# A change to a kernel

A Trainium2 kernel in raw Bass. Each change is traced through the code before it is run; then its result is given, and at the end why.

## The inputs

From the reference program:

~~~python
D_MODEL = 1024
BATCH = 1
SEQ = 256
DEPTH = 2
SSM_GROUPS = 32
SSM_GROUP_CH = 16
SSM_WIDTH = SSM_GROUPS * SSM_GROUP_CH
SSM_STATE = 64
DT_MIN = 0.001
DT_MAX = 0.1
N_HEADS = 8
HEAD_DIM = 64
ATTN_WIDTH = N_HEADS * HEAD_DIM
MOBA_BLOCK = 256
MOBA_TOPK = 3
Q_BLOCK = 128
ROPE_THETA = 10000.0
D_IN = SSM_WIDTH + 3 * ATTN_WIDTH + 2 * D_MODEL
N_GROUPS = 4
EXPERTS_PER_GROUP = 8
N_EXPERTS = N_GROUPS * EXPERTS_PER_GROUP
EXPERT_TOPK = 2
D_EXPERT = 512
EXPERT_ROWS = 256
NORM_EPS = 1e-6
kernel_name = "hybrid_s5_moba_hmoe_trunk"
~~~

The reference program's inputs, by name, type and shape:

~~~text
x: float32 [1, 256, 1024]
norm1_g: float32 [2, 1024]
w_in: float32 [2, 1024, 4096]
ssm_a_re: float32 [2, 32, 64]
ssm_a_im: float32 [2, 32, 64]
ssm_log_dt: float32 [2, 32]
ssm_b_re: float32 [2, 32, 64, 16]
ssm_b_im: float32 [2, 32, 64, 16]
ssm_c_re: float32 [2, 32, 16, 64]
ssm_c_im: float32 [2, 32, 16, 64]
ssm_d: float32 [2, 512]
w_glu: float32 [2, 512, 2048]
q_norm_g: float32 [2, 64]
k_norm_g: float32 [2, 64]
w_attn: float32 [2, 512, 1024]
w_out: float32 [2, 1024, 1024]
norm2_g: float32 [2, 1024]
router_w_group: float32 [2, 1024, 4]
router_b_group: float32 [2, 4]
router_w_expert: float32 [2, 1024, 32]
router_b_expert: float32 [2, 32]
w_gate_up: float32 [2, 32, 1024, 1024]
w_down: float32 [2, 32, 512, 1024]
~~~

## The kernel

This version passes the check below. Parts that the changes do not touch are left out, as marked.

~~~python
import math
from contextlib import ExitStack
import numpy as np
import concourse.bass as bass
from concourse import mybir
F32 = mybir.dt.float32
I32 = mybir.dt.int32
U32 = mybir.dt.uint32
ALU = mybir.AluOpType
ACT = mybir.ActivationFunctionType
AX = mybir.AxisListType
P = 128
DEPTH = 2
D = 1024
SEQ = 256
NT = SEQ // P
# ... lines 17 to 19 left out
TILES = GROUPS * NSTATE // P
QUADS = TILES // 4
HALF = SEQ // 2
TW = HALF + 1
# ... lines 24 to 35 left out
EXTRA = SEQ // SLOTS
# ... lines 37 to 60 left out
def constants():
    c = np.zeros((P, N_CONST), np.float32)
    def put(name, value):
        a, b = CONST[name]
        c[:, a:b] = value
    row = np.arange(P)[:, None]
# ... lines 67 to 72 left out
    ang = np.arange(SEQ, dtype=np.float32)[:, None] * inv[None, :]
# ... lines 74 to 92 left out
class Counted:
    def __init__(self, start, per):
        self.start, self.per, self.n = start, per, 0
    def add(self):
        self.n += 1
    def value(self):
        return self.start + self.n
    def next(self):
        self.add()
        return self.value()
    def close(self):
        assert self.n == self.per, (self.n, self.per)
def trunk(nc, x, norm1_g, w_in, ssm_a_re, ssm_a_im, ssm_log_dt, ssm_b_re, ssm_b_im, ssm_c_re, ssm_c_im,
# ... lines 106 to 110 left out
    per, ahead = {}, {}
    def signal(name, times=1, start=0):
        sem = ctx.enter_context(nc.semaphore(name))
        per[sem.name], ahead[sem.name] = times, start
        return sem
    def at(sem, rnd, k):
        return rnd * per[sem.name] + k + ahead[sem.name]
    def counted(sem, rnd):
        return Counted(at(sem, rnd, 0), per[sem.name])
    ps = ctx.enter_context(nc.psum_tensor("ps", [P, 8, 512], F32))[:]
    xs = sb("xs", NT * D).rearrange("p (t d) -> p t d", t=NT)
    hT_all = sb("hT", KC * SEQ)
# ... lines 123 to 190 left out
    pre = a_(2048).rearrange("p (v i t) -> p v i t", v=4, i=4)
# ... lines 192 to 201 left out
    rms_inv = vtok_cols[:, 0:SEQ]
    exp_tmp = a_(128).rearrange("p (m n) -> p m n", m=4)
    one = a_(48).rearrange("p (m n) -> p m n", m=3)
# ... lines 205 to 219 left out
    b_lhs_cols = a_(2048)
    c_lhs_cols = a_(1536)
    cosT = a_(TILES * TW).rearrange("p (i t) -> p i t", i=TILES)
    sinT = a_(TILES * TW).rearrange("p (i t) -> p i t", i=TILES)
    edge = a_(32).rearrange("p (q r i) -> p q r i", q=QUADS, r=2)
    b_lhs = b_lhs_cols.rearrange("p (r o q s) -> p r o q s", r=2, o=2, q=QUADS)
    c_lhs = c_lhs_cols.rearrange("p (v q s) -> p v q s", v=3, q=QUADS)
    b_raw = b_lhs_cols[:, 0:512].rearrange("p (r i h) -> p r i h", r=2, i=TILES)
    c_raw = b_lhs_cols[:, 512:1024].rearrange("p (r q s) -> p r q s", r=2, q=QUADS)
    a_ = region(10 * SLOT + 3 * D)
    xT = xs.rearrange("p t (h c s) -> p t h c s", h=2, c=4)[:, :, 0]
    ybuf = xs.rearrange("p t (h n) -> p t h n", h=2)[:, :, 1]
    back = route_cols.rearrange("p (t s) -> p t s", t=NT)
    match = a_(256)
    pick = match
    backT = a_(256).rearrange("p (t s) -> p t s", t=NT)
    act_buf = rope_cols
    ffT = a_(512).rearrange("p (c s) -> p c s", c=4)
    x_rows = hT_all.rearrange("p (t k q) -> p t k q", t=NT, k=KC)
    x_cols = xs.rearrange("p t (q k) -> p t k q", k=KC)
    act_rows = ffT
    a_ = region(7 * SLOT)
    ov_sel = a_(OV_BLOCKS * NJ).rearrange("p (b j) -> p b j", b=OV_BLOCKS)
    ov_tmp = a_(OV_BLOCKS * NJ).rearrange("p (b j) -> p b j", b=OV_BLOCKS)
    ov_on, ov_cum, ov_v = a_(NJ), a_(NJ), a_(NJ)
    ov_at = a_(OV_BLOCKS)
    const_in, x_in = signal("const_in", 16), signal("x_in", 32)
    layer_in = signal("layer_in", 5 * 16)
    rows_in, setup_in, dt_in = signal("rows_in", 5 * 16), signal("setup_in", 6 * 16), signal("dt_in", 16)
    first_u = [signal(f"first_u{i}", 16) for i in range(2)]
    front_loads = [3, 3, 3, 2, 0, 0, 0, 0, 0, 1, 1]
    unit_loads = [UNITS // 2 + 3, UNITS + 2, UNITS + 1, UNITS, UNITS, UNITS - 1, UNITS - 1, UNITS - 1, UNITS - 2, UNITS // 2, 2]
    landed = [signal(f"landed{i}", 16 * (front_loads[i] + unit_loads[i])) for i in range(RING + 2)]
    tail_in = [signal(f"tail_in{n}", TRIO * 16) for n in range(7)]
    freed = signal("freed", 3)
    ov_landed = signal("ov_landed", 16 * 6 * OV_PAIRS)
    front_used = signal("front_used", FRONT_USES)
    unit_used = signal("unit_used", UNIT_STEPS, UNIT_STEPS)
    ov_used = signal("ov_used", 3 * OV_PAIRS, 1)
    stored = signal("stored", 64)
    act_order, std_ready, rstd_ready = signal("act_order"), signal("std_ready"), signal("rstd_ready", 2)
    x_turned, x_act, x_dve, router_ready = signal("x_turned", 4), signal("x_act", 3), signal("x_dve", 2), signal("router_ready")
    mid_std, mid_rstd = signal("mid_std", 2), signal("mid_rstd", 2)
    diag_ready, hT_mm, spread_mm, spread, hT_ready = signal("diag_ready", 2), signal("hT_mm", 4), signal("spread_mm"), signal("spread"), signal("hT_ready", 8)
    u_mm, uT_ready, k_mm = (signal(n) for n in ("u_mm", "uT_ready", "k_mm"))
    q_raw, k_raw, v_raw = (signal(n, 2) for n in ("q_raw", "k_raw", "v_raw"))
    rope_ready, qk_sq, qk_ss, qk_std = signal("rope_ready"), signal("qk_sq", 4), signal("qk_ss", 2), signal("qk_std", 2)
    qk_inv = signal("qk_inv", 2)
    q_roped, k_roped = signal("q_roped", 2), signal("k_roped", 2)
    qk_turned, qT_ready, kT_ready = signal("qk_turned", 2), signal("qT_ready", 2), signal("kT_ready", 2)
# ... lines 270 to 275 stand in the diff
    gate_mm, gate_out = signal("gate_mm", 6), signal("gate_out", 8)
    glu_mm, glu_tanh, glu_out = signal("glu_mm", 3), signal("glu_tanh", 4), signal("glu_out", 4)
    ya_mm, mixed = signal("ya_mm", 3), signal("mixed", 4)
    mixT_mm, mixT_act, mixT_dve = signal("mixT_mm", 4), signal("mixT_act", 2), signal("mixT_dve", 2)
    wo_done, x_mid, x_sum, x_new = signal("wo_done", 3), signal("x_mid", 4), signal("x_sum", 4), [signal(f"x_new{t}", 2) for t in range(NT)]
    vec_mm, vec_ready = signal("vec_mm"), signal("vec_ready")
    turn_ready, one_ready, turns_ready, tables_ready = signal("turn_ready"), signal("one_ready", 2), signal("turns_ready", 2), signal("tables_ready")
    sin_ready, half_ready = signal("sin_ready", 2), signal("half_ready", 2)
    f_ready, expanded = signal("f_ready"), signal("expanded", 4)
    bt_mm, ct_mm, b_ready, c_ready = signal("bt_mm"), signal("ct_mm"), signal("b_ready", 4), signal("c_ready", 3)
    logits_mm, group_max, group_exp, top_diff, top_exp = (signal(n, k) for n, k in (
        ("logits_mm", NT), ("group_max", 1), ("group_exp", 2), ("top_diff", 1), ("top_exp", 1)))
    assigned = signal("assigned", NT)
# ... lines 289 to 295 stand in the diff
        s = {}
        s["match"] = signal(prefix + "match", gathers)
        for n in ("gathered", "xT"):
            s[n] = signal(prefix + n, 2 * gathers)
        for n in ("back", "tanh", "silu", "h", "ffT_mm", "backT_mm", "ffT", "backT", "y0_mm", "y0", "y1"):
            s[n] = signal(prefix + n, pairs)
        return s
    main, over = pair_signals("m_", UNITS, UNITS), pair_signals("ov_", OV_PAIRS, OV_PAIRS + 2)
    Y_BANK = (2, 2, 2, 2, 2, 2, 2, 7)
    GATE_BANK = (0, 1, 0, 1, 0, 3, 3, 3)
    GLU_BANK = (4, 6, 4, 6)
    WO_BANK = (4, 6)
    LOGIT_BANK = (4, 0)
    def wide(ap, axis, shape):
        return ap.unsqueeze(axis).to_broadcast([P] + list(shape))
    win_d = w_in.rearrange("l (k p) n -> l p k n", p=P)
    wattn_d = w_attn.rearrange("l (k p) n -> l p k n", p=P)
    wglu_d = w_glu.rearrange("l (k p) n -> l p k n", p=P)
    wout_d = w_out.rearrange("l (k p) n -> l p k n", p=P)
    wgu_d = w_gate_up.rearrange("l e (p k) n -> (l e) p k n", p=P)
    wdn_d = w_down.rearrange("l e (p k) n -> (l e) p k n", p=P)
    U0, V0, GS, GA = 0, D, 2 * D, 3 * D
    def flat(ap):
        return ap.rearrange("o p c n -> (o p) c n")
    def expert_part(index, i):
        if i >= 2 * TRIO:
            return flat(wdn_d[bass.ds(index, 1)])
        return flat(wgu_d[bass.ds(index, 1), :, 4 * (i // TRIO):4 * (i // TRIO) + 4, :])
    block = ctx.enter_context(nc.Block())
    @block.sync
    def _(sp):
        sp.dma_start(const("ident"), consts[:, 0:P]).then_inc(x_in, 16)
        sp.dma_start(xs, x.rearrange("o (t p) d -> p (o t) d", p=P)).then_inc(x_in, 16)
        for l in range(DEPTH):
            one_layer = bass.ds(l, 1)
            def load_rows(i, w, k, c):
                sp.dma_start(wide_slot(i), flat(w[one_layer, :, k:k + 4, c:c + D])).then_inc(landed[i], 16)
            def load_glu(i, k):
                sp.dma_start(slot_cols(i).rearrange("p (k n) -> p k n", k=2),
                             flat(wglu_d[one_layer, :, k:k + 2, :])).then_inc(landed[i], 16)
            def load_layer(dst, src):
                sp.dma_start(dst, src).then_inc(layer_in, 16)
            def load_expert(i, index):
                sp.dma_start(wide_slot(i), expert_part(index, i)).then_inc(landed[i], 16)
            def load_setup(dst, src):
                sp.dma_start(dst, src).then_inc(setup_in, 16)
            if l:
                sp.wait_ge(unit_used, at(unit_used, l, -2))
            if l:
                load_rows(0, win_d, 0, U0)
# ... lines 346 to 405 left out
            for n, (part, a, b) in enumerate(((0, 0, 1), (0, 1, 2), (0, 2, 4), (1, 0, 2), (1, 2, 4))):
                if n in (0, 1, 3):
                    sp.wait_ge(freed, at(freed, l, (1, 2, 0, 3)[n]))
                else:
                    sp.wait_ge(unit_used, at(unit_used, l, part + 1))
# ... lines 411 to 413 left out
                for e, index in ((1, duo + 1 if part else second + 1), (0, duo if part else second), (2, second + 2)):
                    load_piece(TRIO * part + e, index, a, 3 if n == 2 and e == 1 else b, landed[TRIO * part + e])
# ... lines 416 to 422 left out
            for part in (1, 2):
                sp.wait_ge(unit_used, at(unit_used, l, 4 + part))
                sp.sem_inc(settled, 1)
                for e in range(2):
                    load_expert(TRIO * part + e, second + e)
            def load_unit(u, home):
                first = l * EXPERTS + (u - 1) * TRIO
                sp.dma_start(wide_slot(home), expert_part(first, 0)).then_inc(landed[home], 16)
                for part in range(3):
                    sp.wait_ge(unit_used, at(unit_used, l, u * 3 + (part - 2)))
                    sp.sem_inc(settled, 1)
                    for e in range(TRIO):
                        if part or e:
                            load_expert(TRIO * part + e, first + e)
# ... lines 437 to 444 left out
            most = sp.value_load(ov_flag[0:1, 0:1], min_val=0, max_val=SEQ)
            with sp.If(most > 0):
# ... lines 447 to 451 left out
                with sp.Fori(0, OV_PAIRS) as i:
                    sp.wait_ge(ov_used, at(ov_used, l, i * 3))
                    for e in range(2):
                        expert = sp.value_load(ov_ids[0:1, bass.ds(i * 2 + e, 1)], min_val=0, max_val=EXPERTS - 1)
                        for part in range(3):
                            slot = TRIO * part + e
# ... lines 458 to 467 left out
            for part in (1, 2):
                sp.wait_ge(unit_used, at(unit_used, l, 3 * (UNITS - 2) + part + 1))
                sp.sem_inc(settled, 1)
                for n, (a, b) in enumerate(((0, 2), (2, 3), (3, 4))):
                    if part == 2 and n == 2:
                        break
                    for e in range(TRIO):
                        load_piece(TRIO * part + e, last + e, a, b, tail_in[3 * part - 3 + n])
            for half in range(2):
                c = slice(512 * half, 512 * half + 512)
# ... lines 478 to 480 left out
        for half in range(2):
            c = slice(512 * half, 512 * half + 512)
# ... lines 483 to 487 left out
    def _(pe):
        def norm(n):
            for k in range(KC):
# ... lines 491 to 495 left out
                for t in range(NT):
                    mm = pe.transpose(ps[:, k // 2, (k % 2) * SEQ + t * P:(k % 2) * SEQ + (t + 1) * P],
# ... lines 498 to 521 left out
            mm.then_inc(ct_mm, 1)
        pe.sem_inc(unit_used, ahead[unit_used.name])
        pe.sem_inc(ov_used, ahead[ov_used.name])
        pe.wait_ge(x_in, 32)
        norm(0)
        setup_vectors(0)
        for l in range(DEPTH):
            def weights(i, turn):
                pe.wait_ge(landed[i], at(landed[i], l, 16 * (turn + 1)))
            def project_u():
                for k in range(KC):
                    pe.wait_ge(hT_ready, at(hT_ready, l, k + 1))
                    if k % 4 == 0 and l:
                        weights(k // 4, 0)
                    elif k % 4 == 0:
                        pe.wait_ge(first_u[k // 4], 16)
                    for c in range(4):
                        mm = pe.matmul(ps[:, 4 + c // 2, (c % 2) * SEQ:(c % 2 + 1) * SEQ],
                                       wide_slot(k // 4)[:, k % 4, c * P:(c + 1) * P], hT[:, k],
                                       start=(k == 0 and c % 2 == 0), stop=(k == KC - 1), skip_group_check=True)
                mm.then_inc(u_mm, 1)
            def spread_rms():
                pe.wait_ge(diag_ready, at(diag_ready, l, 2))
                for t in range(NT):
                    mm = pe.matmul(ps[:, 6, t * P:(t + 1) * P], const("ones"), diag[:, t], start=True, stop=True)
                mm.then_inc(spread_mm, 1)
            def project_qk(which):
                if which == "q":
                    pe.wait_ge(hT_ready, at(hT_ready, l, KC))
                bank, slot, col = {"q": (0, 0, 512), "k": (2, 2, 0)}[which]
                for k in range(KC):
                    if k % 4 == 0:
                        weights(slot + k // 4, 0)
                    for t in range(NT):
                        mm = pe.matmul(ps[:, bank + t], hT[:, k, t * P:(t + 1) * P],
                                       wide_slot(slot + k // 4)[:, k % 4, col:col + 512], start=(k == 0), stop=(k == KC - 1))
                mm.then_inc(k_mm if which == "k" else front_used, 1)
            def project_v(t):
                if t == 0:
                    pe.wait_ge(uT_ready, at(uT_ready, l, 1))
                    pe.wait_ge(vec_ready, at(vec_ready, l, 1))
                for k in range(KC):
                    mm = pe.matmul(ps[:, 6 + t], hT[:, k, t * P:(t + 1) * P], wide_slot(2 + k // 4)[:, k % 4, 512:D],
                                   start=(k == 0), stop=(k == KC - 1))
                if t == NT - 1:
                    mm.then_inc(front_used, 1)
            def scan_input(k):
                half, q = divmod(k, 4)
                if k == 0:
# ... lines 571 to 584 stand in the diff
            def scan_output(k):
                q = k % 4
                if k == 0:
                    pe.wait_ge(c_ready, at(c_ready, l, 3))
                if 1 <= k < 7:
                    pe.wait_ge(y_ready, at(y_ready, l, k))
                pe.wait_ge(rotated, at(rotated, l, 4 * (k + 1)))
                for v in range(4):
                    for j in range(4):
                        mm = pe.matmul(ps[32 * j:32 * j + 32, Y_BANK[k], 0:P],
                                       c_lhs[:, (0, 1, 2, 2)[v], q, 32 * j:32 * j + 32], post[:, v, j],
                                       start=(v == 0), stop=(v == 3), skip_group_check=True)
                mm.then_inc(y_done, 1)
            def turn_heads(w):
                if w == 0:
                    pe.wait_ge(q_roped, at(q_roped, l, 2))
                    pe.wait_ge(gate_out, at(gate_out, l, 5))
                else:
                    pe.wait_ge(k_roped, at(k_roped, l, 2))
                    pe.wait_ge(qT_ready, at(qT_ready, l, 2))
                for t in range(NT):
                    for c in range(4):
                        mm = pe.transpose(ps[:, c // 2, (c % 2) * SEQ + t * P:(c % 2) * SEQ + (t + 1) * P],
                                          raw[:, 2 * w + t, c * P:(c + 1) * P], const("ident"))
                mm.then_inc(qk_turned, 1)
            BATCH = [(0, range(0, 8)), (1, range(0, 4)), (1, range(4, 8))]
            def bank(b):
                return (0, 2, 0)[b]
            def scores(b):
                tile, heads = BATCH[b]
                n = P * (tile + 1)
                if b == 0:
                    pe.wait_ge(gate_out, at(gate_out, l, 5))
                    pe.wait_ge(qT_ready, at(qT_ready, l, 2))
                    pe.wait_ge(kT_ready, at(kT_ready, l, 2))
                if b == 1:
                    pe.wait_ge(y_ready, at(y_ready, l, 7))
                    pe.wait_ge(gate_out, at(gate_out, l, 8))
                if b == 2:
                    pe.wait_ge(o_ready, at(o_ready, l, 1))
                for i, h in enumerate(heads):
                    r = slice(64 * (h % 2), 64 * (h % 2) + 64)
                    mm = pe.matmul(ps[:, bank(b) + h % 2, (i // 2) * n:(i // 2 + 1) * n],
                                   qT[r, h // 2, tile * P:(tile + 1) * P], kT[r, h // 2, 0:n], start=True, stop=True)
                mm.then_inc(scored, 1)
            def turn_probs(b):
                pe.wait_ge(exped, at(exped, l, (8, 12, 16)[b]))
                for j in range(8):
                    mm = pe.transpose(ps[:, bank(b) + j // 4, (j % 4) * P:(j % 4 + 1) * P], probs[:, j * P:(j + 1) * P],
# ... lines 634 to 637 left out
                pe.wait_ge(pT_ready, at(pT_ready, l, 2 * (b + 1)))
                for i, h in enumerate(heads):
                    s = (h % 2) * (len(heads) // 2) + i // 2
                    for c in range(tile + 1):
                        j = s * (tile + 1) + c
                        mm = pe.matmul(ps[:, bank(b), i * HD:(i + 1) * HD], probs[:, j * P:(j + 1) * P],
                                       vtok[:, c, h * HD:(h + 1) * HD], start=(c == 0), stop=(c == tile))
                mm.then_inc(pv_done, 1)
            def turn_attention():
                pe.wait_ge(o_ready, at(o_ready, l, 3))
                for t in range(NT):
                    for c in range(4):
                        mm = pe.transpose(ps[:, 2 + c // 2, (c % 2) * SEQ + t * P:(c % 2) * SEQ + (t + 1) * P],
                                          attn[:, t, c * P:(c + 1) * P], const("ident"))
                mm.then_inc(o_turned, 1)
            def gate(j, ks=range(KC)):
                of_attention, u = divmod(j, 4)
                t, half = divmod(u, 2)
                slot = 2 * of_attention
                if u == 0:
                    weights(slot, 1)
                    weights(slot + 1, 1)
                if 0 in ks:
                    if j < 2:
                        pe.wait_ge(b_ready, at(b_ready, l, 4))
                    elif j < 5:
                        pe.wait_ge(gate_out, at(gate_out, l, j - 1))
                    elif j == 5:
                        pe.wait_ge(c_ready, at(c_ready, l, 3))
                    else:
                        pe.wait_ge(gate_out, at(gate_out, l, j))
                for k in ks:
                    mm = pe.matmul(ps[:, GATE_BANK[j]], hT[:, k, t * P:(t + 1) * P],
                                   wide_slot(slot + k // 4)[:, k % 4, 512 * half:512 * half + 512],
                                   start=(k == 0), stop=(k == KC - 1))
                if KC - 1 in ks:
                    mm.then_inc(front_used if u == 3 else gate_mm, 1)
            def attention_project(u):
                t, half = divmod(u, 2)
                if u == 0:
                    pe.wait_ge(oT_ready, at(oT_ready, l, 2))
                    weights(2, 2)
                if u >= 2:
                    pe.wait_ge(mixed, at(mixed, l, u - 1))
                for c in range(4):
                    mm = pe.matmul(ps[:, u % 2], oT[:, c, t * P:(t + 1) * P],
                                   wide_slot(2)[:, c, 512 * half:512 * half + 512], start=(c == 0), stop=(c == 3))
                mm.then_inc(front_used if u == 3 else ya_mm, 1)
            def ssm_project(u, ks=range(4)):
                t, half = divmod(u, 2)
# ... lines 688 to 694 stand in the diff
                        pe.wait_ge(y_ready, at(y_ready, l, 8))
                    else:
                        pe.wait_ge(glu_out, at(glu_out, l, u - 1))
                for k in ks:
                    for w in range(2):
                        mm = pe.matmul(ps[:, GLU_BANK[u] + w], uT[:, k, t * P:(t + 1) * P],
                                       slot_cols(k // 2).rearrange("p (k c n) -> p k c n", k=2, c=2)[:, k % 2, w, 512 * half:512 * half + 512],
                                       start=(k == 0), stop=(k == 3))
                if 3 in ks:
                    mm.then_inc(front_used if u == 3 else glu_mm, 1)
            def turn_mix(t):
                pe.wait_ge(mixed, at(mixed, l, 2 * (t + 1)))
                if t:
                    pe.wait_ge(mixT_act, at(mixT_act, l, t))
                    pe.wait_ge(mixT_dve, at(mixT_dve, l, t))
                for c in range(KC):
                    mm = pe.transpose(ps[:, 2 + c // 4, (c % 4) * P:(c % 4 + 1) * P], mix[:, t, c * P:(c + 1) * P],
                                      const("ident"))
                    if c % 4 == 3:
                        mm.then_inc(mixT_mm, 1)
            def project_out(t, half, ks=range(KC)):
                if half == 0 and 0 in ks:
                    pe.wait_ge(mixT_act, at(mixT_act, l, t + 1))
                    pe.wait_ge(mixT_dve, at(mixT_dve, l, t + 1))
                    pe.wait_ge(glu_out, at(glu_out, l, 3 + t))
                for k in ks:
                    if t == 0 and half == 0 and k % 4 == 0:
                        weights(9 + k // 4, 0)
                    mm = pe.matmul(ps[:, WO_BANK[t] + half], hT[:, k, t * P:(t + 1) * P],
                                   wide_slot(9 + k // 4)[:, k % 4, 512 * half:512 * half + 512], start=(k == 0), stop=(k == KC - 1))
                if KC - 1 in ks:
                    mm.then_inc(front_used if t and half else wo_done, 1)
            def turn_x(t, half):
                pe.wait_ge(x_mid, at(x_mid, l, 2 * t + half + 1))
                for c in range(4 * half, 4 * half + 4):
                    bank = 1 if t and c >= 6 else 2 * t + half
                    mm = pe.transpose(ps[:, bank, (c % 4) * P:(c % 4 + 1) * P], xs[:, t, c * P:(c + 1) * P], const("ident"))
                mm.then_inc(x_turned, 1)
            def route(t, half):
                if t == 0 and half == 0:
                    pe.wait_ge(router_ready, at(router_ready, l, 1))
                if (t, half) != (0, 1):
                    pe.wait_ge(x_act, at(x_act, l, 2 * t + half - t + 1))
                if half:
                    pe.wait_ge(x_dve, at(x_dve, l, t + 1))
                for k in range(4 * half, 4 * half + 4):
                    mm = pe.matmul(ps[:, LOGIT_BANK[t], 0:36], hT[:, k, t * P:(t + 1) * P], router_w[:, k],
                                   start=(k == 0), stop=(k == KC - 1))
                if half:
# ... lines 744 to 847 left out
            def unit(i, experts, lane_cols, first=False, last=False, turn=0, odd=False):
                def arrived(part):
                    for e in range(experts):
                        slot = TRIO * part + e
# ... lines 852 to 857 left out
                        else:
                            pieces = 0 if first else (2, 1, 0)[part] - (e == 2)
# ... lines 860 to 862 left out
                for h in range(2):
# ... lines 864 to 868 left out
                    for k in range(4 * h, 4 * h + 4):
# ... lines 870 to 873 left out
                        for half in range(2):
                            for n in range(4):
                                r = slice(LANE * n, LANE * (n + 1))
# ... lines 877 to 886 left out
                def down(c, half):
                    for n in range(4):
                        r = slice(LANE * n, LANE * (n + 1))
# ... lines 890 to 910 left out
            def pair(S, i):
                pe.wait_ge(S["xT"], at(S["xT"], l, 2 * i + 2))
                for k in range(KC):
                    for half in range(2):
                        for e in range(2):
                            rows_e = slice(SLOTS * e, SLOTS * (e + 1))
# ... lines 917 to 924 left out
                for half in range(2):
                    for c in range(4):
                        for e in range(2):
                            rows_e = slice(SLOTS * e, SLOTS * (e + 1))
# ... lines 929 to 959 left out
            most = pe.value_load(ov_flag[0:1, 0:1], min_val=0, max_val=SEQ)
# ... lines 961 to 977 left out
    def _(act):
# ... lines 979 to 988 left out
        def norm_squares(n):
# ... lines 990 to 992 left out
            act.wait_ge(act_order, A.value())
# ... lines 994 to 999 left out
        def setup_sines(n, h):
# ... lines 1001 to 1004 left out
            act.activation(sinT[:, 8 * h:8 * h + 8], turn_a[:, h], ACT.Sin, scale=TWO_PI).then_inc(sin_ready, 1)
# ... lines 1006 to 1009 left out
        for l in range(DEPTH):
# ... lines 1011 to 1030 left out
            def save(k):
                act.wait_ge(scanned, at(scanned, l, k + 1))
                act.copy(edge[:, k], wst[:, :, :, HALF - 1]).then_inc(saved, 1)
# ... lines 1034 to 1124 left out
            def x_square(t, half):
                c = slice(512 * half, 512 * half + 512)
# ... lines 1127 to 1171 left out
            most = act.value_load(ov_flag[0:1, 0:1], min_val=0, max_val=SEQ)
# ... lines 1173 to 1188 left out
    def _(ve):
# ... lines 1190 to 1196 left out
        def norm_turned(n, gain):
            for k in range(KC):
                if k % 2 == 0:
                    ve.wait_ge(hT_mm, at(hT_mm, n, k // 2 + 1))
                ve.tensor_scalar(hT[:, k], ps[:, k // 2, (k % 2) * SEQ:(k % 2 + 1) * SEQ], gain[:, k:k + 1], None,
                                 ALU.mult).then_inc(hT_ready, 1)
        def angles(S, h):
            a, b = turn_a[:, h], turn_b[:, h]
            tiles = slice(8 * h, 8 * h + 8)
            step = wide(const("step"), 1, [8, TW])
            ve.tensor_tensor(a, step, wide(turns_hi[:, tiles], 2, [8, TW]), ALU.mult).then_inc(dve_layer, 1)
# ... lines 1208 to 1212 left out
            ve.tensor_tensor(b, step, wide(turns_lo[:, tiles], 2, [8, TW]), ALU.mult).then_inc(dve_layer, 1)
# ... lines 1214 to 1219 left out
        def exp(S, out, x, n):
# ... lines 1221 to 1227 left out
            for part in (LN2_HIGH, LN2_LOW):
                ve.scalar_tensor_tensor(r, k, -part, r, ALU.mult, ALU.add).then_inc(dve_layer, 1)
# ... lines 1230 to 1292 left out
            ve.wait_ge(dve_layer, S.next())
            ve.tensor_tensor(f_re, f_re, den, ALU.mult).then_inc(dve_layer, 1)
            ve.wait_ge(dve_layer, S.next())
            ve.tensor_tensor(f_im, a_bar_im, a_re, ALU.mult).then_inc(dve_layer, 1)
            ve.wait_ge(dve_layer, S.next())
            ve.tensor_tensor(sc1, sc0, a_im, ALU.mult).then_inc(dve_layer, 1)
            ve.wait_ge(dve_layer, S.next())
            ve.tensor_tensor(f_im, f_im, sc1, ALU.subtract).then_inc(dve_layer, 1)
            ve.wait_ge(dve_layer, S.next())
            ve.tensor_tensor(f_im, f_im, den, ALU.mult).then_inc(f_ready, 1)
        def setup_second(n, S):
            for h in range(2):
                ve.wait_ge(half_ready, at(half_ready, n, h + 1))
                b = turn_b[:, h]
                ins = ve.tensor_scalar(cosT[:, 8 * h:8 * h + 8], b, -2.0, 1.0, ALU.mult, ALU.add)
                if h == 0:
                    ins.then_inc(dve_layer, 1)
                    ve.wait_ge(dve_layer, S.next())
                else:
                    ins.then_inc(tables_ready, 1)
                    ve.wait_ge(sin_ready, at(sin_ready, n, 2))
                    ve.wait_ge(tables_ready, at(tables_ready, n, 1))
        take_vectors(0)
        norm_turned(0, turned("norm1"))
        ve.wait_ge(const_in, 16)
        norm_scale(0)
        for l in range(DEPTH):
            L = counted(dve_layer, l)
            for ap, value in ((glog[:, :, 0:8 - EGROUPS], -BIG), (ov_slot, -1.0), (ov_weight, 0.0), (chosen[:, TRIO * (UNITS - 1):], 1.0)):
                ve.memset(ap, value).then_inc(dve_layer, 1)
                ve.wait_ge(dve_layer, L.next())
            setup_first(l, L)
            ve.wait_ge(spread_mm, at(spread_mm, l, 1))
            ve.tensor_copy(rms_inv, ps[:, 6, 0:SEQ]).then_inc(spread, 1)
            ve.wait_ge(spread, at(spread, l, 1))
            ve.wait_ge(u_mm, at(u_mm, l, 1))
            ve.tensor_tensor(uT, ps[:, 4:6].rearrange("p b (q s) -> p (b q) s", q=2), wide(rms_inv, 1, [QUADS, SEQ]),
                             ALU.mult).then_inc(uT_ready, 1)
            angles(L, 0)
            angles(L, 1)
            setup_second(l, L)
            def head_rms(w):
                ve.wait_ge(qk_sq, at(qk_sq, l, 2 * w + 2))
                ve.tensor_reduce(head_ss[:, 2 * w:2 * w + 2], squares.rearrange("p t (h d) -> p t h d", h=HEADS), AX.X,
                                 ALU.add).then_inc(qk_ss, 1)
                ve.wait_ge(qk_std, at(qk_std, l, w + 1))
                ve.reciprocal(head_ss[:, 2 * w:2 * w + 2], head_rs[:, 2 * w:2 * w + 2]).then_inc(qk_inv, 1)
            head_rms(0)
            head_rms(1)
# ... lines 1342 to 1360 stand in the diff
                    ve.wait_ge(rotated, at(rotated, l, 4 * k))
                if 0 < k <= 4:
                    ve.wait_ge(saved, at(saved, l, k))
                if half:
                    ve.wait_ge(carried, at(carried, l, q + 1))
                for j in range(4):
                    for r in range(2):
                        first = 0.0 if half == 0 else carry[:, r, 4 * q + j:4 * q + j + 1]
                        ins = ve.tensor_tensor_scan(wst[:, r, j], decay[:, 4 * q + j:4 * q + j + 1].to_broadcast([P, HALF]),
                                                    pre[:, 2 * r, j], first, ALU.mult, ALU.add)
                ins.then_inc(scanned, 1)
            def skip(k):
                half, q = divmod(k, 4)
                ve.wait_ge(y_done, at(y_done, l, k + 1))
                if k > 0:
                    ve.wait_ge(z_ready, at(z_ready, l, k))
                ve.scalar_tensor_tensor(y1, uT[:, q, half * HALF:(half + 1) * HALF], turned("skip")[:, q:q + 1],
                                        ps[:, Y_BANK[k], 0:P], ALU.mult, ALU.add).then_inc(y_ready, 1)
            def softmax_in(b):
                ve.wait_ge(scored, at(scored, l, b + 1))
                if b > 0:
                    ve.wait_ge(pv_done, at(pv_done, l, b))
                bank = (0, 2, 0)[b]
                flat_ps = ps[:, bank:bank + 2].rearrange("p b n -> p (b n)")
                if b == 0:
                    v, w = (z.rearrange("p (s k) -> p s k", s=8) for z in (probs, flat_ps))
                    ve.tensor_tensor(v, w, wide(const("causal"), 1, [8, P]), ALU.add).then_inc(dve_layer, 1)
                    ve.wait_ge(dve_layer, L.next())
                    ve.tensor_reduce(row_max, v, AX.X, ALU.max).then_inc(dve_layer, 1)
                    ve.wait_ge(dve_layer, L.next())
                    n = 8
                else:
                    v, w = (z.rearrange("p (s c k) -> p s c k", s=4, c=2) for z in (probs, flat_ps))
                    ve.tensor_copy(v[:, :, 0], w[:, :, 0]).then_inc(dve_layer, 1)
                    ve.wait_ge(dve_layer, L.next())
                    ve.tensor_tensor(v[:, :, 1], w[:, :, 1], wide(const("causal"), 1, [4, P]), ALU.add).then_inc(dve_layer, 1)
                    ve.wait_ge(dve_layer, L.next())
                    ve.tensor_reduce(row_max[:, 0:4], probs.rearrange("p (s k) -> p s k", s=4), AX.X, ALU.max).then_inc(dve_layer, 1)
                    ve.wait_ge(dve_layer, L.next())
                    n = 4
                ve.tensor_scalar(row_max[:, 0:n], row_max[:, 0:n], -ATT_SCALE, None, ALU.mult).then_inc(maxed, 1)
            def attention_out(b):
                ve.wait_ge(pv_done, at(pv_done, l, b + 1))
                n = (8, 4, 4)[b]
                ve.reciprocal(row_inv[:, 0:n], row_sum[:, 0:n]).then_inc(dve_layer, 1)
                ve.wait_ge(dve_layer, L.next())
                dst = attn[:, (0, 1, 1)[b], (0, 0, 256)[b]:(512, 256, 512)[b]].rearrange("p (h d) -> p h d", h=n)
                ve.tensor_tensor(dst, ps[:, (0, 2, 0)[b], 0:n * HD].rearrange("p (h d) -> p h d", h=n),
                                 wide(row_inv[:, 0:n], 2, [n, HD]), ALU.mult).then_inc(o_ready, 1)
# ... lines 1410 to 1448 left out
            def residual(t, half):
# ... lines 1450 to 1453 left out
                c = slice(512 * half, 512 * half + 512)
# ... lines 1455 to 1560 left out
            trios = slice(0, TRIO * (UNITS - 1))
            duo = slice(TRIO * (UNITS - 1), EXPERTS)
# ... lines 1563 to 1570 left out
            ve.wait_ge(dve_layer, L.value())
# ... lines 1572 to 1663 left out
            most = ve.value_load(ov_flag[0:1, 0:1], min_val=0, max_val=SEQ)
            with ve.If(most > 0):
                Q = counted(dve_list, l)
                def by_round(z):
                    return z.rearrange("p (r e) -> p r e", r=EXTRA)
                ve.tensor_tensor(by_round(ov_on), wide(left, 1, [EXTRA, EXPERTS]), wide(const("ov_limit"), 2, [EXTRA, EXPERTS]), ALU.is_gt).then_inc(dve_list, 1)
                ve.wait_ge(dve_list, Q.next())
                ve.tensor_tensor_scan(ov_cum, const("ones")[:, 0:NJ], ov_on, 0.0, ALU.mult, ALU.add).then_inc(dve_list, 1)
                ve.wait_ge(dve_list, Q.next())
                ve.tensor_tensor(ov_sel, wide(ov_cum, 1, [OV_BLOCKS, NJ]), wide(const("ov_block"), 2, [OV_BLOCKS, NJ]), ALU.is_equal).then_inc(dve_list, 1)
                ve.wait_ge(dve_list, Q.next())
                ve.tensor_tensor(ov_sel, ov_sel, wide(ov_on, 1, [OV_BLOCKS, NJ]), ALU.mult).then_inc(dve_list, 1)
                ve.wait_ge(dve_list, Q.next())
                ve.tensor_tensor(ov_tmp.rearrange("p b (r e) -> p (b r) e", e=EXPERTS), ov_sel.rearrange("p b (r e) -> p (b r) e", e=EXPERTS),
                                 wide(const("expert"), 1, [OV_BLOCKS * EXTRA, EXPERTS]), ALU.mult).then_inc(dve_list, 1)
                ve.wait_ge(dve_list, Q.next())
                ve.tensor_reduce(ov_at, ov_tmp, AX.X, ALU.add).then_inc(dve_list, 1)
                ve.wait_ge(dve_list, Q.next())
                ve.tensor_copy(ov_ids, ov_at).then_inc(ov_listed, 1)
                served, beyond = trio_tmp[:, 0:EXPERTS], trio_tmp[:, EXPERTS:2 * EXPERTS]
                ve.tensor_scalar(served, chosen, float(LANE), float(LANE), ALU.mult, ALU.add).then_inc(dve_list, 1)
                ve.wait_ge(dve_list, Q.next())
                for t in range(NT):
                    ve.tensor_tensor(beyond, slot_of[:, t], served, ALU.subtract).then_inc(dve_list, 1)
                    ve.wait_ge(dve_list, Q.next())
                    ve.tensor_tensor(by_round(ov_v), wide(beyond, 1, [EXTRA, EXPERTS]), wide(const("ov_limit"), 2, [EXTRA, EXPERTS]),
                                     ALU.subtract).then_inc(dve_list, 1)
                    ve.wait_ge(dve_list, Q.next())
                    ve.tensor_tensor(ov_tmp, ov_sel, wide(ov_v, 1, [OV_BLOCKS, NJ]), ALU.mult).then_inc(dve_list, 1)
                    ve.wait_ge(dve_list, Q.next())
                    ve.tensor_reduce(ov_slot[:, t, 0:OV_BLOCKS], ov_tmp, AX.X, ALU.add).then_inc(dve_list, 1)
                    ve.wait_ge(dve_list, Q.next())
                    for r in range(EXTRA):
                        e = slice(r * EXPERTS, (r + 1) * EXPERTS)
                        ve.tensor_tensor(ov_tmp[:, :, e], ov_sel[:, :, e], wide(weight_of[:, t], 1, [OV_BLOCKS, EXPERTS]), ALU.mult).then_inc(dve_list, 1)
                        ve.wait_ge(dve_list, Q.next())
                    ve.tensor_reduce(ov_weight[:, t, 0:OV_BLOCKS], ov_tmp, AX.X, ALU.add).then_inc(dve_list, 1)
                    ve.wait_ge(dve_list, Q.next())
# ... lines 1702 to 1718 left out
            with ve.Else():
                for s in [dve_list, ov_listed] + [over[n] for n in ("match", "xT", "back", "silu", "h", "backT", "y1")]:
# ... lines 1721 to 1737 left out
    def _(pool):
# ... lines 1739 to 1761 left out
        for l in range(DEPTH):
# ... lines 1763 to 1779 left out
            def rotate(k):
                half, q = divmod(k, 4)
                tiles = slice(4 * q, 4 * q + 4)
                pool.wait_ge(scanned, at(scanned, l, k + 1))
                if k > 0:
                    pool.wait_ge(y_done, at(y_done, l, k))
                for v, (table, r) in enumerate(((cosT, 0), (sinT, 1), (sinT, 0), (cosT, 1))):
                    pool.tensor_tensor(post[:, v], wst[:, r], table[:, tiles, 0:HALF], ALU.mult).then_inc(rotated, 1)
                if half == 0:
                    cs, sn = (wide(table[:, tiles, HALF], 1, [2, 4]) for table in (cosT, sinT))
                    c = carry[:, :, tiles]
                    pool.wait_ge(saved, at(saved, l, k + 1))
                    pool.tensor_tensor(c[:, 0:2], edge[:, q], cs, ALU.mult).then_inc(pool_layer, 1)
                    pool.tensor_tensor(c[:, 2:4], edge[:, q], sn, ALU.mult).then_inc(pool_layer, 1)
# ... lines 1794 to 1798 left out
            def gelu(k):
# ... lines 1800 to 1803 left out
                pool.tensor_tensor(uT[:, q, half * HALF:(half + 1) * HALF], y2, y1, ALU.mult).then_inc(z_ready, 1)
# ... lines 1805 to 1836 left out
def kernel(**inputs):
# ... lines 1838 to 1850 left out
    args.append(nc.dram_tensor("out_dram", (1, SEQ, D), _mybir.dt.float32, kind="ExternalOutput").ap())
# ... lines 1852 to 1854 left out
~~~

## The check

Each version is built for the chip and then run in the instruction-level simulator with its race detector on. The run must end, and the outputs must be finite and agree with the reference within bounds. A version can fail by a data race, a semaphore race, a deadlock, NaN or inf, wrong values, a read of memory that it has not written, or a refusal by the build. The simulator fills memory that was never written with NaN and refuses most reads of bytes that still belong to an earlier tile. The race detector takes semaphore waits and drains, with what follows from them, as order. Queue order serves between TensorE's matmuls and transposes, except in the row-tile case below; on another engine it does not order a compute instruction's write after an earlier compute instruction's read, whatever the distance. It also counts as data races, when nothing orders them, two engines on one PSUM bank and 32-partition quadrant, reads included; two matmuls from different row tiles of one tiling mode into one bank and quadrant; and two Pool instructions in which different Q7 cores both read or both write the same 16 partitions, the cores being counted from each operand's start partition. A wait on an engine's compute instruction covers its earlier compute instructions. Most reads of SBUF or PSUM bytes last written under another tensor's name are refused, padding included.

## Change 1, to the kernel above

~~~diff
--- before.py
+++ after.py
@@ -270,6 +270,7 @@
     scored, maxed, exped = signal("scored", 3), signal("maxed", 3), signal("exped", 16)
     p_turned, pT_ready, pv_done, o_ready = signal("p_turned", 3), signal("pT_ready", 6), signal("pv_done", 3), signal("o_ready", 3)
     o_turned, oT_ready = signal("o_turned"), signal("oT_ready", 2)
+    taken = signal("taken", 8)
     bu_done, scanned, rotated, carried = signal("bu_done", 8), signal("scanned", 8), signal("rotated", 32), signal("carried", 4)
     saved, y_square = signal("saved", 4), signal("y_square", 16)
     y_done, y_ready, gelu_in, gelu_tanh, z_ready = (signal(n, 16 if n == "gelu_tanh" else 8) for n in ("y_done", "y_ready", "gelu_in", "gelu_tanh", "z_ready"))
@@ -289,7 +290,7 @@
     pos_mm, routed, ov_listed = (signal(n) for n in ("pos_mm", "routed", "ov_listed"))
     spared = signal("spared", 2)
     x_rows_ready = signal("x_rows_ready", 2)
-    dve_layer, dve_list = signal("dve_layer", 194), signal("dve_list", 25)
+    dve_layer, dve_list = signal("dve_layer", 186), signal("dve_list", 25)
     settled = signal("settled")
     pool_layer = signal("pool_layer", 31)
     def pair_signals(prefix, pairs, gathers):
@@ -571,14 +572,14 @@
                     pe.wait_ge(uT_ready, at(uT_ready, l, 1))
                 if k == 0:
                     pe.wait_ge(b_ready, at(b_ready, l, 4))
-                if k == 1:
                     pe.wait_ge(v_raw, at(v_raw, l, 2))
-                if k >= 2:
-                    pe.wait_ge(scanned, at(scanned, l, k - 1))
+                if k >= 1:
+                    pe.wait_ge(taken, at(taken, l, k))
                 for part in range(2):
-                    for j in (0, 2, 1, 3):
-                        r = slice(64 * (j // 2), 64 * (j // 2) + 64)
-                        mm = pe.matmul(ps[:, 4 + 2 * (k % 2) + j // 2, (2 * part + j % 2) * P:(2 * part + j % 2 + 1) * P],
+                    for j in range(4):
+                        r = slice(32 * j, 32 * j + 32)
+                        c = SEQ * (k % 2) + P * part
+                        mm = pe.matmul(ps[:, 4 + j, c:c + P],
                                        b_lhs[r, part, j % 2, q], uT[r, q, half * HALF:(half + 1) * HALF],
                                        start=True, stop=True)
                 mm.then_inc(bu_done, 1)
@@ -688,7 +689,7 @@
                 if 0 in ks:
                     pe.wait_ge(z_ready, at(z_ready, l, 4 * (t + 1)))
                     if u == 0:
-                        pe.wait_ge(scanned, at(scanned, l, 7))
+                        pe.wait_ge(scanned, at(scanned, l, 8))
                         weights(0, 2)
                         weights(1, 2)
                     elif u == 1:
@@ -1342,19 +1343,20 @@
             def scan(k):
                 half, q = divmod(k, 4)
                 tiles = slice(4 * q, 4 * q + 4)
-                b = 4 + 2 * (k % 2)
                 ve.wait_ge(bu_done, at(bu_done, l, k + 1))
-                cs, sn = (x[:, tiles, 0:HALF].rearrange("p (b j) t -> p b j t", b=2) for x in (cosT, sinT))
-                re, im = (ps[:, b:b + 2, r * SEQ:(r + 1) * SEQ].rearrange("p b (j t) -> p b j t", j=2) for r in range(2))
-                out4 = [pre[:, v].rearrange("p (b j) t -> p b j t", b=2) for v in range(4)]
+                cs, sn = (x[:, tiles, 0:HALF] for x in (cosT, sinT))
+                re, im = (ps[:, 4:8, SEQ * (k % 2) + P * r:SEQ * (k % 2) + P * r + P] for r in range(2))
                 if k > 0:
                     ve.wait_ge(scanned, at(scanned, l, k))
-                for o, x, table in ((0, re, cs), (1, im, sn), (2, im, cs), (3, re, sn)):
-                    ve.tensor_tensor(out4[o], x, table, ALU.mult).then_inc(dve_layer, 1)
+                for o, x, table in ((0, re, cs), (1, im, sn), (2, im, cs)):
+                    ve.tensor_tensor(pre[:, o], x, table, ALU.mult).then_inc(dve_layer, 1)
                     L.add()
-                ve.wait_ge(dve_layer, L.value() - 2)
+                ve.tensor_tensor(pre[:, 3], re, sn, ALU.mult).then_inc(taken, 1)
+                ve.wait_ge(dve_layer, L.value() - 1)
                 ve.tensor_tensor(pre[:, 0], pre[:, 0], pre[:, 1], ALU.add).then_inc(dve_layer, 1)
-                ve.wait_ge(dve_layer, L.next() - 1)
+                L.add()
+                ve.wait_ge(dve_layer, L.value() - 1)
+                ve.wait_ge(taken, at(taken, l, k + 1))
                 ve.tensor_tensor(pre[:, 2], pre[:, 2], pre[:, 3], ALU.subtract).then_inc(dve_layer, 1)
                 ve.wait_ge(dve_layer, L.next())
                 if k > 0:
~~~

### Trace

1. The hunks, in order.
- Hunk 1: new semaphore `taken`, 8 per layer.
- Hunk 2: `dve_layer` per-layer count 194 to 186.
- Hunk 3: `scan_input`. The `v_raw` wait moves from k=1 to k=0; `scanned >= k-1` becomes `taken >= k`. Operand rows become 32-partition slices `32*j`. Output becomes `ps[:, 4 + j, c:c + P]` with `c = SEQ*(k%2) + P*part`. Touches banks 4 to 7, `b_lhs`, `uT`.
- Hunk 4: `ssm_project(0)` waits `scanned` 8 instead of 7.
- Hunk 5: `scan` reads `ps[:, 4:8, ...]`, writes `pre[:, o]` directly; the fourth product increments `taken`; waits on `dve_layer` are recounted.

2. Does the `dve_layer` count close? Before, each `scan` made 4 products, one add and one subtract: 6 increments, with 4 `L.add()` and 2 `L.next()`. After: 3 products, the add, the subtract: 5 increments, with 3 `L.add()`, 1 `L.add()`, 1 `L.next()`. Eight scans lose 8, and 194 - 8 = 186. `taken` is incremented once per scan, 8 per layer, matching `signal("taken", 8)`.

3. The waits inside `scan`, with base count B. Products reach B+1, B+2, B+3. `L.value() - 1` = B+2 covers `pre[:, 0]` and `pre[:, 1]` before the add. After the add, `L.value() - 1` = B+3 covers `pre[:, 2]`, and `taken >= k+1` covers `pre[:, 3]`. `L.next()` = B+5 covers add and subtract before the scans. The overwrite of `pre` on trip k follows `scanned >= k`, which covers every earlier Vector access to `pre`. Nothing is open here.

4. Shapes. `pre[:, o]` is [128, 4, 128]; `cosT[:, tiles, 0:HALF]` is [128, 4, 128]; `re` is banks 4:8 by 128 columns, [128, 4, 128]. One input is PSUM, one SBUF. Index i of `pre` is bank 4+i, so j maps to tile 4q+j. Before, bank `j // 2` and column block `j % 2` gave the same flattened index j. The mapping is kept.

5. PSUM layout over the trips. k=0: columns 0:128 (re) and 128:256 (im) in each of banks 4, 5, 6, 7. k=1: columns 256:384 and 384:512 of the same four banks. k=4: 0:256 again. k=7: 256:512. Every trip now uses all four banks, so TensorE writing trip k must not overlap Vector reading trip k-1, though columns differ. `pe.wait_ge(taken, at(taken, l, k))` waits for the fourth product of scan k-1, the last PSUM read of that scan, and covers the three before it. Vector reads trip k after `bu_done >= k+1`, on the last matmul, and the Trainium skill, page "TensorE: Matmul & The Clock Gate", states matmuls complete in program order. Deadlock cannot form from this pair alone: inside `scan(k-1)`, `taken` k waits only for `bu_done` k and `scanned` k-1.

6. Row tiles. Matmul j reads partitions 32j to 32j+31, so four row tiles run. Tile j writes only bank 4+j, both parts. No bank receives two different row tiles within `scan_input`. Across trips the order is `bu_done`, then `taken`. Each matmul has `start=True, stop=True`, so the clearing of written-bits over a bank harms no open sum; the re columns keep their data. Start partitions 0, 32, 64, 96 are the tile positions the same page allows, and both operands use the same `r`. Whether the builder accepts a 32-row operand at 96 is not shown in the printed lines.

7. Values: does the 32-row contraction drop a term? Old: tile j contracted 64 rows `64*(j//2)` with `b_lhs[r, part, j % 2, q]`. Partitions of `uT[:, q]` are 128 channels, 8 groups of 16. TILES = 32*64/128 = 16, so a tile holds 2 groups, 32 channels, and tile 4q+j uses channels 32j to 32j+31. The old form selected the 32 rows through `o = j % 2`, which must be zero in the other 32 rows of the 64 for the kernel to pass. For j=0, o=0 holds rows 0:32; j=1, o=1 rows 32:64; j=2, o=0 rows 64:96; j=3, o=1 rows 96:128. The new slices are exactly those, and `scan_output` pairs `post[:, v, j]` with output partitions `32*j`, agreeing with this order. The new reads are a subset of the old bytes. The writer of `b_lhs` is left out.

8. First trip: who last used banks 6 and 7? Old trip 0 used 4 and 5 only. Bank 6 is read by Vector for `rms_inv`, before `uT_ready`, which k=0 awaits. Banks 6 and 7 take `project_v`, whose evacuation signals `v_raw`; the wait for 2 now stands at k=0. Does the earlier wait hang? It would if `project_v(1)` were issued after `scan_input(0)` on TensorE. The call order of the TensorE functions is left out. The setup transposes behind `bt_mm` and `ct_mm` and their banks are left out too; `b_ready` 4 is awaited at k=0, `c_ready` is not awaited in `scan_input` before or after.

9. Last trips: other users of banks 4 to 7. `Y_BANK[7] = 7`: `scan_output(7)` writes bank 7 after `rotated >= 32`, which follows `scanned >= 8`, so all scan reads are done. `ssm_project(0)` writes banks 4 and 5 (`GLU_BANK[0] + w`). Scan 7 now reads those, and the wait is raised to `scanned` 8, which covers it. Does this hang? `scanned` 8 needs `bu_done` 8, so `scan_input(7)` must precede `ssm_project(0)` on TensorE. In the old code `ssm_project(0)` needed `z_ready` 4 and `scanned` 7, which permits an order with `scan_input(7)` later. In that order the old kernel had banks 6, 7 free for it. The usual pipeline issues input k+1 ahead, since the old wait was `scanned >= k-1`; the order lines are left out. Vector must also reach `scan(7)` without needing anything TensorE issues after `ssm_project(0)`; that sequence is not printed either. `ssm_project(1)` waits `y_ready` 8, later still.

10. Removed wait `scanned >= k-1`. It guarded the PSUM pair reused two trips back; `taken >= k` is later than the PSUM reads of both earlier scans. It also stalls TensorE at `scan_input(k)` until scan k-1 has started, where the old code needed scan k-2 finished. A cycle arises if Vector, between `scan(k-2)` and `scan(k-1)`, waits on TensorE work issued after `scan_input(k)`, such as `y_done` in `skip` or `scored`. With Vector order scan(k-1) then skip(k-2) no cycle forms; the interleaving is left out.

11. Neighbours on TensorE. `scores` uses 64-row tiles into banks 0 to 3, `gate` and `scan_output` use banks 0 to 3 and 7 with full rows; none shares a bank with a running `scan_input`.

12. Weighing. Counts, shapes, values and bank guards all close on printed lines. No fault is certain. The possible ones rest on unseen call order (steps 8 to 10, a deadlock) and on the builder's handling of row tile 96. The riskiest new access is the TensorE write into banks 4 to 7 while the previous scan's columns sit there, closed by `pe.wait_ge(taken, at(taken, l, k))`. The forecast is a pass.

Verdict before the run: it passes the check (chance of passing: 66 in 100).

### Result

The version passed the check. It also gave the right result on a Trainium2 chip.

## Why change 1 passed

A near version failed with a data race:

~~~text
PsumBankConflict: PSUM bank conflict (core 0): PE WRITE(ps) and the earlier PE WRITE(ps) both use PSUM bank 4, partitions 0-31, and nothing orders them: the earlier instruction is PE instruction #116 and engine PE is only synchronized with PE instructions through #91. PSUM collision: two Tensor Engine matmuls from different row tiles (stationary operands at SBUF partitions 0 and 32, tiling mode 32x128) write the same PSUM bank quadrant (partitions 0-127 and 0-127) without ordering. The PE array runs different row tiles of one tiling mode concurrently; on trn2 this is NRT error 1004 (PSUM_COLLISION) at 4 or more fp32 columns per matmul and silently wrong sums at 1-2 columns.
[cut]
~~~

From that version to this one (the hunks that bear on the fault; 2 others are left out):

~~~diff
--- before.py
+++ after.py
@@ -271,4 +271,5 @@
     p_turned, pT_ready, pv_done, o_ready = signal("p_turned", 3), signal("pT_ready", 6), signal("pv_done", 3), signal("o_ready", 3)
     o_turned, oT_ready = signal("o_turned"), signal("oT_ready", 2)
+    taken = signal("taken", 8)
     bu_done, scanned, rotated, carried = signal("bu_done", 8), signal("scanned", 8), signal("rotated", 32), signal("carried", 4)
     saved, y_square = signal("saved", 4), signal("y_square", 16)
@@ -572,12 +573,12 @@
                 if k == 0:
                     pe.wait_ge(b_ready, at(b_ready, l, 4))
-                if k == 1:
                     pe.wait_ge(v_raw, at(v_raw, l, 2))
-                if k >= 2:
-                    pe.wait_ge(scanned, at(scanned, l, k - 1))
+                if k >= 1:
+                    pe.wait_ge(taken, at(taken, l, k))
                 for part in range(2):
-                    for j in (0, 2, 1, 3):
+                    for j in range(4):
                         r = slice(32 * j, 32 * j + 32)
-                        mm = pe.matmul(ps[:, 4 + 2 * (k % 2) + j // 2, (2 * part + j % 2) * P:(2 * part + j % 2 + 1) * P],
+                        c = SEQ * (k % 2) + P * part
+                        mm = pe.matmul(ps[:, 4 + j, c:c + P],
                                        b_lhs[r, part, j % 2, q], uT[r, q, half * HALF:(half + 1) * HALF],
                                        start=True, stop=True)
@@ -1343,17 +1344,18 @@
                 half, q = divmod(k, 4)
                 tiles = slice(4 * q, 4 * q + 4)
-                b = 4 + 2 * (k % 2)
                 ve.wait_ge(bu_done, at(bu_done, l, k + 1))
-                cs, sn = (x[:, tiles, 0:HALF].rearrange("p (b j) t -> p b j t", b=2) for x in (cosT, sinT))
-                re, im = (ps[:, b:b + 2, r * SEQ:(r + 1) * SEQ].rearrange("p b (j t) -> p b j t", j=2) for r in range(2))
-                out4 = [pre[:, v].rearrange("p (b j) t -> p b j t", b=2) for v in range(4)]
+                cs, sn = (x[:, tiles, 0:HALF] for x in (cosT, sinT))
+                re, im = (ps[:, 4:8, SEQ * (k % 2) + P * r:SEQ * (k % 2) + P * r + P] for r in range(2))
                 if k > 0:
                     ve.wait_ge(scanned, at(scanned, l, k))
-                for o, x, table in ((0, re, cs), (1, im, sn), (2, im, cs), (3, re, sn)):
-                    ve.tensor_tensor(out4[o], x, table, ALU.mult).then_inc(dve_layer, 1)
+                for o, x, table in ((0, re, cs), (1, im, sn), (2, im, cs)):
+                    ve.tensor_tensor(pre[:, o], x, table, ALU.mult).then_inc(dve_layer, 1)
                     L.add()
-                ve.wait_ge(dve_layer, L.value() - 2)
+                ve.tensor_tensor(pre[:, 3], re, sn, ALU.mult).then_inc(taken, 1)
+                ve.wait_ge(dve_layer, L.value() - 1)
                 ve.tensor_tensor(pre[:, 0], pre[:, 0], pre[:, 1], ALU.add).then_inc(dve_layer, 1)
-                ve.wait_ge(dve_layer, L.next() - 1)
+                L.add()
+                ve.wait_ge(dve_layer, L.value() - 1)
+                ve.wait_ge(taken, at(taken, l, k + 1))
                 ve.tensor_tensor(pre[:, 2], pre[:, 2], pre[:, 3], ALU.subtract).then_inc(dve_layer, 1)
                 ve.wait_ge(dve_layer, L.next())
~~~

The easiest place to break was the cut to 32-row operands, `r = slice(32 * j, 32 * j + 32)`, which makes four row tiles. The deciding rule is in the message and in the Trainium skill, page "PSUM — Partial Sum Buffer": matmuls from different row tiles of one tiling mode must not write one bank and quadrant without ordering; queue order does not serve.

The near version kept the bank `4 + 2 * (k % 2) + j // 2`. On trip 0, j=0 (partition 0) and j=1 (partition 32) both write bank 4, matching the message: bank 4, stationary operands at partitions 0 and 32, mode 32x128. In the original kernel these lines were safe because `slice(64 * (j // 2), 64 * (j // 2) + 64)` put both writers of a bank in one 64-row tile.

The passing version writes `ps[:, 4 + j, c:c + P]`: one bank per row tile on every trip. All trips then share banks 4 to 7 with Vector's reads, and `pe.wait_ge(taken, at(taken, l, k))` holds trip k until the last PSUM read of scan k-1, `ve.tensor_tensor(pre[:, 3], re, sn, ALU.mult).then_inc(taken, 1)`. A version without that wait is not run. The count falls by one per scan, 194 - 8 = 186.

The trace in hindsight. Step 6 decided it: tile j writes only bank 4+j; step 5 closed the new sharing with `taken`. Step 11 holds: `GATE_BANK` holds 0, 1 and 3 and `Y_BANK` 2 and 7, together banks 0 to 3 and 7, and both functions contract over all 128 rows. It leaves out that `scan_output` writes 32-partition column tiles, `ps[32 * j:32 * j + 32, Y_BANK[k], 0:P]`; for bank 7 its conclusion rests on step 9. Steps 8 to 10 rested on left-out call order, step 7 on the unprinted writer of `b_lhs`, step 6 on the builder accepting partition 96. The pass settles these: no hang, accepted build, right values, also on the chip.

To carry over. When a change narrows matmul operands to smaller row tiles, list for each matmul its operand start partition and its output bank, and check that no two row tiles of one tiling mode write one bank and quadrant unordered. If banks are reassigned for that, find the wait that keeps the next trip's writes behind the last read of those banks.
